# A change to a kernel

A Trainium2 kernel in Tile for eight cores. Each change is traced through the code before it is run; then its result is given, and at the end why.

## The inputs

From the reference program:

~~~python
D_MODEL = 2048
BATCH = 1
SEQ = 512
DEPTH = 1
HEAD_DIM = 128
BLOCK = 128
EPS = 1e-6
A_PATTERNS = ((128, 1), (512, 4), (2048, 16))
A_GROUPS = 3
A_HEADS_PER_GROUP = 4
A_HEADS = A_GROUPS * A_HEADS_PER_GROUP
A_OUT = A_HEADS_PER_GROUP * HEAD_DIM
B_Q_HEADS = 8
B_KV_HEADS = 2
B_WINDOW = 128
B_OUT = B_Q_HEADS * HEAD_DIM
C_HEADS = 4
C_OUT = C_HEADS * 2 * HEAD_DIM
N_MEM = 256
M_HEADS = 4
M_OUT = M_HEADS * HEAD_DIM
N_BRANCH = 4
BRANCH_WIDTHS = (A_OUT, B_OUT, C_OUT, M_OUT)
BRANCH_TOTAL = A_OUT + B_OUT + C_OUT + M_OUT
QK_A_Q, QK_A_K, QK_B_Q, QK_B_K, QK_C_Q, QK_C_K, QK_M_Q, QK_M_K = 0, 1, 2, 3, 4, 5, 6, 7
N_QK_NORMS = 8
N_LAMBDA_VECS = 4
D_IN = sum(IN_SIZES)
kernel_name = "hybrid_dilated_swa_diff_memory_gated"
_drawn_inputs = setup_float32
def setup_float32(seed: int = 0) -> dict:
    key = jax.random.key(0)
    ks = jax.random.split(key, 13)
    f = jnp.float32
    nrm = jax.random.normal
    x = nrm(ks[0], (BATCH, SEQ, D_MODEL), f)
    mem = nrm(ks[1], (BATCH, N_MEM, D_MODEL), f)
    norm_g = 1.0 + 0.02 * nrm(ks[2], (DEPTH, D_MODEL), f)
    w_in = nrm(ks[3], (DEPTH, D_MODEL, D_IN), f) * (D_MODEL ** -0.5)
    b_gate = 0.1 * nrm(ks[4], (DEPTH, N_BRANCH, D_MODEL), f)
    qk_gain = 1.0 + 0.02 * nrm(ks[5], (DEPTH, N_QK_NORMS, HEAD_DIM), f)
    sinks = 0.5 * nrm(ks[6], (DEPTH, B_Q_HEADS), f)
    lam = 0.1 * nrm(ks[7], (DEPTH, N_LAMBDA_VECS, HEAD_DIM), f)
    subln_g = 1.0 + 0.02 * nrm(ks[8], (DEPTH, 2 * HEAD_DIM), f)
    mem_norm_g = 1.0 + 0.02 * nrm(ks[9], (DEPTH, D_MODEL), f)
    w_mem_kv = nrm(ks[10], (DEPTH, D_MODEL, 2 * M_HEADS * HEAD_DIM), f) * (D_MODEL ** -0.5)
    row_scale = jnp.concatenate([jnp.full((w,), w ** -0.5, f) for w in BRANCH_WIDTHS])
    w_branch = nrm(ks[11], (DEPTH, BRANCH_TOTAL, D_MODEL), f) * row_scale[None, :, None]
    w_out = nrm(ks[12], (DEPTH, D_MODEL, D_MODEL), f) * (D_MODEL ** -0.5)
    return {"x": x, "mem": mem, "norm_g": norm_g, "w_in": w_in, "b_gate": b_gate,
            "qk_gain": qk_gain, "sinks": sinks, "lam": lam, "subln_g": subln_g,
            "mem_norm_g": mem_norm_g, "w_mem_kv": w_mem_kv, "w_branch": w_branch, "w_out": w_out}
def setup_float32(seed=0):
    import zlib
    import numpy as np
    out = dict(_drawn_inputs(seed))
    spreads = {}
    factors = {'norm_g': 5.199,
     'b_gate': 5.198,
     'qk_gain': 7.945,
     'sinks': 5.99,
     'subln_g': 8.0,
     'mem_norm_g': 8.0}
    for name, (base, spread) in spreads.items():
        noise = np.random.default_rng([zlib.crc32(name.encode()), seed]).standard_normal(out[name].shape)
        drawn = base * np.exp(spread * noise) if base else spread * noise
        out[name] = __import__('jax').numpy.asarray(drawn.astype(out[name].dtype))
    for name, factor in factors.items():
        out[name] = (out[name] * factor).astype(out[name].dtype)
    return out
def setup_inputs():
    return {k: jnp.asarray(v).astype(jnp.bfloat16) for k, v in setup_float32(0).items()}
~~~

## The kernel

This version passes the check below.

~~~python
import numpy as np
import concourse.bass as bass
from concourse import mybir
from concourse.libnrt import (
    PhysicalAddress,
    get_dma_mask_from_physical,
    logical_to_physical_core_id,
)
BF = mybir.dt.bfloat16
F16 = mybir.dt.float16
F32 = mybir.dt.float32
A = mybir.AluOpType
AF = mybir.ActivationFunctionType
AX = mybir.AxisListType
GROUPS = [list(range(8))]
D = 2048
KT = 16
EPS = 1e-6
SCALE = 128.0**-0.5
LAM_INIT = 0.2
NEG = -1e30
BIG = 3e38
OFF_AQ, OFF_AK, OFF_AV = 0, 1536, 3072
OFF_BQ, OFF_BK, OFF_BV = 4608, 5632, 5888
OFF_CQ, OFF_CK, OFF_CV = 6144, 7168, 8192
OFF_MQ = 9216
OFF_ZA, OFF_ZB, OFF_ZC, OFF_ZM = 9728, 10240, 11264, 12288
OFF_G = 12800
def input_shard_spec():
    return {}
def _tables():
    out = np.zeros((2, 128, 3072), np.float32)
    q = np.arange(128)
    for s in range(2):
        delta = 1 - 2 * s
        def seg(j, keys, own, lo):
            base = 2 * (keys[None, :] - j[:, None])
            dist = -(base + (0 if own else delta))
            return np.where((dist >= 0) & (dist <= lo), base, NEG)
        parts = []
        for lim in (1 << 20, 127):
            parts += [seg(q, np.arange(128), True, lim), seg(q, np.arange(128), False, lim)]
            parts += [seg(128 + q, np.arange(256), True, lim), seg(128 + q, np.arange(256), False, lim)]
        for u in range(2):
            parts += [seg(2 * q + u, np.arange(256), True, 128), seg(2 * q + u, np.arange(256), False, 128)]
            d4 = 4 * (q[None, :] - q[:, None])
            parts.append(np.where(d4 <= 0, d4, NEG))
            parts.append(np.where((d4 <= 0) & (d4 % 16 == 0), d4, NEG))
        out[s] = np.concatenate(parts, axis=1)
    return out
def _core_vec():
    out = np.zeros((8, 8), np.float32)
    for c in range(8):
        p, s = c // 2, c % 2
        sl = [2.0 ** (-2 * (p + 1)), 2.0 ** -(2 * p + 1), 2.0 ** -(2 * p + 2)]
        out[c, 0:3] = sl
        out[c, 3:6] = [(1 - 2 * s) * v for v in sl]
    return out
def kernel(tc, ins, outs):
    import ml_dtypes
    from contextlib import ExitStack
    nc = tc.nc
    out_d = outs[0][0]
    pid = nc.partition_id()
    p = pid // 2
    s = pid % 2
    w_in = ins["w_in"][0].rearrange("(k q) c -> q k c", q=128)
    w_mem = ins["w_mem_kv"][0].rearrange("(k q) c -> q k c", q=128)
    w_br = ins["w_branch"][0].rearrange("(k q) c -> q k c", q=128)
    w_o = ins["w_out"][0].rearrange("(k q) c -> q k c", q=128)
    x_par = ins["x"][0].rearrange("(j two) d -> two j d", two=2)
    mem = ins["mem"][0]
    tab_d = nc.inline_tensor(_tables().astype(ml_dtypes.bfloat16), name="dist_tab")
    cv_d = nc.inline_tensor(_core_vec(), name="core_vec")
    with ExitStack() as st:
        cp = st.enter_context(tc.sbuf_pool(name="cp", bufs=1))
        wp = st.enter_context(tc.sbuf_pool(name="wp", bufs=1))
        tp = st.enter_context(tc.sbuf_pool(name="tp", bufs=1))
        pp = st.enter_context(tc.psum_pool(name="pp", bufs=1))
        def ps_proj(name="pj"):
            return pp.tile([128, 512], F32, name=name, tag="pj", bufs=3)
        def ps_ss(name="ss"):
            return pp.tile([128, 512], F32, name=name, tag="ss", bufs=1)
        def ps_sc(name="sc"):
            return pp.tile([128, 512], F32, name=name, tag="sc", bufs=2)
        def ps_t(name="pt", dtype=F16):
            return pp.tile([128, 8, 128], dtype, name=name, tag="pt", bufs=1)
        def ps_o(name="po"):
            return pp.tile([128, 256], F32, name=name, tag="po", bufs=1)
        xr = [tp.tile([128, D], BF, name=f"xr{b}", tag="xr", bufs=2) for b in range(2)]
        for b, lo, hi in ((0, 0, 1024), (0, 1024, 2048), (1, 0, 2048)):
            nc.sync.dma_start(
                out=xr[b][:, lo:hi],
                in_=x_par[bass.ds(s, 1), b * 128 : b * 128 + 128, lo:hi].rearrange("o j d -> (o j) d"),
            )
        nc.scalar.preload_act_table_set("natural_log_exp_and_others")
        vrow = cp.tile([48, 128], BF, name="vrow")
        nc.sync.dma_start(out=vrow[0:16, :], in_=ins["norm_g"][0].rearrange("(k q) -> k q", q=128))
        nc.sync.dma_start(out=vrow[16:32, :], in_=ins["mem_norm_g"][0].rearrange("(k q) -> k q", q=128))
        nc.sync.dma_start(out=vrow[32:40, :], in_=ins["qk_gain"][0])
        for dt in range(2):
            nc.sync.dma_start(
                out=vrow[40 + 4 * dt : 44 + 4 * dt, :], in_=ins["b_gate"][0][:, bass.ds(pid * 256 + dt * 128, 128)]
            )
        queue = []
        def stream(out, in_, depth=2):
            ins_ = nc.sync.dma_start(out=out, in_=in_).ins
            if len(queue) >= depth:
                tc.add_manual_dep(
                    ins_,
                    queue[-depth],
                    mybir.DependencyInfo(mybir.DependencyClass.Sync, mybir.DependencyReason.DATA),
                    reason="queue depth",
                )
            queue.append(ins_.name)
        def wload(name, parts):
            t = wp.tile([128, KT, 256], BF, name=name, tag="w", bufs=6)
            c = 0
            for src, off, n in parts:
                stream(t[:, :, c : c + n], src[:, :, bass.ds(off, n)])
                c += n
            return t
        wcv = wload("wcv", [(w_in, OFF_CV + p * 256, 256)])
        wck = wload("wck", [(w_in, OFF_CK + p * 256, 256)])
        wcq = wload("wcq", [(w_in, OFF_CQ + p * 256, 256)])
        cv = cp.tile([128, 8], F32, name="cv")
        nc.sync.dma_start(out=cv[:], in_=cv_d[bass.ds(pid, 1), :].to_broadcast([128, 8]))
        wbq = wload("wbq", [(w_in, OFF_BQ + p * 256, 256)])
        wg = {}
        wg[2] = wload("wg2", [(w_in, OFF_G + 2 * D + pid * 256, 256)])
        raw = tp.tile([128, 3072], BF, name="raw", tag="raw")
        stream(raw[:], tab_d[bass.ds(s, 1), :, :].rearrange("o q f -> (o q) f"))
        lamr = tp.tile([128, 512], BF, name="lamr", tag="yo", bufs=2)
        nc.sync.dma_start(
            out=lamr[:], in_=ins["lam"][0:1, :, :].rearrange("o a b -> o (a b)").to_broadcast([128, 512])
        )
        snk16 = cp.tile([128, 2], BF, name="snk16")
        nc.sync.dma_start(out=snk16[:], in_=ins["sinks"][0:1, bass.ds(p * 2, 2)].to_broadcast([128, 2]))
        sub16 = cp.tile([128, 256], BF, name="sub16")
        nc.sync.dma_start(out=sub16[:], in_=ins["subln_g"][0:1, :].to_broadcast([128, 256]))
        wbkv = wload("wbkv", [(w_in, OFF_BK + (p // 2) * 128, 128), (w_in, OFF_BV + (p // 2) * 128, 128)])
        from concourse.masks import make_identity
        id16 = cp.tile([128, 128], F16, name="id16")
        idb = cp.tile([128, 128], BF, name="idb")
        make_identity(nc, id16[:])
        make_identity(nc, idb[:])
        ones = cp.tile([128, 128], BF, name="ones")
        nc.vector.memset(ones[:], 1.0 / 128)
        wsrc = tp.tile([128, 512], BF, name="wsrc", tag="sq", bufs=2)
        nc.vector.memset(wsrc[:], 1.0)
        wps = ps_sc("wps")
        for n in range(13):
            nc.tensor.matmul(wps[:], ones[:], wsrc[:], start=n == 0, stop=n == 12)
        epst = cp.tile([128, 1], F32, name="epst")
        nc.vector.memset(epst[:], EPS)
        hall = cp.tile([128, 2, KT, 256], F16, name="hall")
        cm = cp.tile([128, 1024], F16, name="cm")
        co = cp.tile([128, 1024], F16, name="co")
        bm = cp.tile([128, 256], F16, name="bm")
        bkv = cp.tile([128, 4, 256], F16, name="bkv")
        mm = cp.tile([128, 256], F16, name="mm")
        mo = cp.tile([128, 256], F16, name="mo")
        am_x = cp.tile([128, 512], F16, name="am_x")
        ao = cp.tile([128, 512], F16, name="ao")
        rc = wp.tile([128, 8, 512], BF, name="rc")
        rb = wp.tile([128, 8, 512], BF, name="rb")
        ra = wp.tile([128, 8, 512], BF, name="ra")
        coll = ExitStack()
        cc = coll.enter_context(
            tc.collective(
                replica_groups=GROUPS,
                shared_outs=[hall[:, 1, :, :], co[:], bkv[:], mo[:], ao[:], rc[:], rb[:], ra[:]],
                sems=8,
            )
        )
        sems = list(cc.sems)
        def pair_swap(cc, recv, dst, src, ns):
            n = None
            for arm in tc.SwitchCoreId([mybir.EngineType.Pool], n=256):
                ph = int(arm) % 128
                to = logical_to_physical_core_id(arm.logical ^ 1, arm.node_id_4, trn_type="TRN2")
                pa = PhysicalAddress.from_phys(to)
                mask = get_dma_mask_from_physical(ph, to)
                n = bin(mask).count("1") if n is None else n
                assert n == bin(mask).count("1")
                cc.remote_dma(dst, src, remote_sem=recv, pid=pa.pnc, routing_id=pa.rid, dma_engine_mask=mask)
            cc.wait_inc(recv, n, acquire=[dst], expected_ns=ns)
        def quad_gather(cc, recv, dst, src, ns):
            for arm in tc.SwitchCoreId([mybir.EngineType.Pool], n=256):
                c = arm.logical % 4
                total = 0
                for d in range(4):
                    to = logical_to_physical_core_id(arm.logical - c + d, arm.node_id_4, trn_type="TRN2")
                    pa = PhysicalAddress.from_phys(to)
                    cc.remote_dma(
                        dst[:, 2 * ((c ^ d) & 1) + c // 2, :], src, remote_sem=recv, pid=pa.pnc, routing_id=pa.rid,
                        dma_engine_mask=get_dma_mask_from_physical(int(arm) % 128, to),
                    )
                    total += bin(get_dma_mask_from_physical(to, int(arm) % 128)).count("1")
                cc.wait_inc(recv, total, acquire=[dst], expected_ns=ns)
        def all_gather(cc, recv, dst, src, pat="R q f -> S q R f"):
            inc = cc.remote_dma_broadcast_einops(dst, src, remote_sem=recv, repeat=pat)
            cc.wait_inc(recv, inc, acquire=[dst])
        vt = cp.tile([128, 48], F32, name="vt")
        vq = cp.tile([128, 8], F32, name="vq")
        bg = cp.tile([128, 8], F32, name="bg")
        def behind(ins_, first):
            tc.add_manual_dep(
                ins_.ins,
                first.ins.name,
                mybir.DependencyInfo(mybir.DependencyClass.NoSync, mybir.DependencyReason.DATA),
                reason="issue order",
            )
        def row_rstd(src, act_only=False):
            ssq = cp.tile([128, 2], F32, name="ssq", bufs=3)
            h = tp.tile([128, D], F16, name="h", tag="h", bufs=2)
            r = cp.tile([128, 1], F32, name="r", bufs=3)
            first = None
            if act_only:
                first = nc.scalar.activation(h[:], src[:], AF.Square, accum_out=r[:])
            else:
                nc.scalar.activation(h[:, 1024:2048], src[:, 1024:2048], AF.Square, accum_out=ssq[:, 0:1])
                nc.vector.tensor_tensor_reduce(
                    h[:, 0:1024], src[:, 0:1024], src[:, 0:1024], 1.0, 0.0, A.mult, A.add, ssq[:, 1:2]
                )
                nc.vector.tensor_tensor(r[:], ssq[:, 0:1], ssq[:, 1:2], A.add)
            nc.scalar.activation(r[:], r[:], AF.Ln, bias=epst[:], scale=1.0 / D)
            last = nc.scalar.activation(r[:], r[:], AF.Exp, scale=-0.5)
            return r, h, first, last
        def norm_transpose(src, rh, goff, put, after=None):
            r, h, _, last = rh
            for half in range(2):
                cols = slice(half * 1024, half * 1024 + 1024)
                one = nc.vector.tensor_scalar(h[:, cols], src[:, cols], r[:], None, A.mult)
                if after is not None:
                    behind(one, after)
            for half in range(2):
                pt = pp.tile([128, 8, 128], F16, name="xt", tag="pj", bufs=3)
                for k in range(8):
                    kk = half * 8 + k
                    nc.tensor.transpose(pt[:, k, :], h[:, kk * 128 : kk * 128 + 128], id16[:])
                nv = 5
                g0 = goff + half * 8
                dst = put(half)
                evac = nc.vector.tensor_tensor(
                    dst[:, 0:nv, :],
                    pt[:, 0:nv, :],
                    vt[:, g0 : g0 + nv].unsqueeze(2).to_broadcast([128, nv, 128]),
                    A.mult,
                )
                for k in range(nv, 8):
                    nc.scalar.activation(dst[:, k, :], pt[:, k, :], AF.Copy, scale=vt[:, g0 + k : g0 + k + 1])
            return evac
        rx = [row_rstd(xr[0]), row_rstd(xr[1], act_only=True)]
        behind(rx[1][2], rx[0][3])
        vps = ps_t("vps", BF)
        nc.tensor.transpose(vps[:, 0, 0:48], vrow[:], idb[0:48, 0:48])
        nc.vector.tensor_copy(vt[:], vps[:, 0, 0:48])
        hown = hall[:, 0, :, :]
        evac = norm_transpose(xr[0], rx[0], 0, lambda half: hall[:, 0, half * 8 : half * 8 + 8, 0:128])
        psv = ps_proj("v0")
        korder = [0, 1, 2, 3, 4, 8, 9, 10, 11, 12, 5, 6, 7, 13, 14, 15]
        for n, k in enumerate(korder):
            nc.tensor.matmul(psv[:, 0:256], hown[:, k, 0:128], wcv[:, k, :], start=n == 0, stop=n == KT - 1)
        nc.scalar.copy(cm[:, 512:768], psv[:, 0:256])
        norm_transpose(xr[1], rx[1], 0, lambda half: hall[:, 0, half * 8 : half * 8 + 8, 128:256], after=evac)
        pair_swap(cc, sems[1], hall[:, 1, :, :], hall[:, 0, :, :], 5000)
        nc.vector.tensor_scalar(vq[:], vt[:, 32:40], SCALE, None, A.mult)
        nc.vector.tensor_scalar(bg[:], vt[:, 40:48], -1.0, None, A.mult)
        tabs = cp.tile([128, 3840], F32, name="tabs")
        def build_tab(dst, src, n_own, n_oth, which):
            nc.vector.tensor_scalar(tabs[:, dst : dst + n_own], raw[:, src : src + n_own], cv[:, which : which + 1], None, A.mult)
            nc.vector.tensor_scalar(
                tabs[:, dst + n_own : dst + n_own + n_oth],
                raw[:, src + n_own : src + n_own + n_oth],
                cv[:, which : which + 1],
                cv[:, 3 + which : 4 + which],
                A.mult,
                A.add,
            )
        TC, TB, TA = 0, 768, 768 * 3
        def build_tabs_c():
            build_tab(TC, 0, 128, 128, 0)
            build_tab(TC + 256, 256, 256, 256, 0)
        def build_tabs_b():
            for i in range(2):
                build_tab(TB + 768 * i, 768, 128, 128, 1 + i)
                build_tab(TB + 768 * i + 256, 1024, 256, 256, 1 + i)
        def build_tabs_a():
            for u in range(2):
                build_tab(TA + 768 * u, 1536 + 768 * u, 256, 256, 0)
                nc.vector.tensor_scalar(
                    tabs[:, TA + 768 * u + 512 : TA + 768 * u + 768],
                    raw[:, 1536 + 768 * u + 512 : 1536 + 768 * u + 768],
                    cv[:, 0:1],
                    None,
                    A.mult,
                )
        snk = cp.tile([128, 2], F32, name="snk")
        nsnk = cp.tile([128, 2], F32, name="nsnk")
        nlam = cp.tile([128, 1], F32, name="nlam")
        subg = cp.tile([128, 256], F32, name="subg")
        def build_small():
            nc.vector.tensor_copy(snk[:], snk16[:])
            nc.vector.tensor_scalar(nsnk[:], snk16[:], -1.0, None, A.mult)
            nc.vector.tensor_scalar(subg[:], sub16[:], 1.0 - LAM_INIT, None, A.mult)
            dots = cp.tile([128, 2], F32, name="dots")
            for i in range(2):
                lj = tp.tile([128, 128], F32, name="lj", tag="sq", bufs=2)
                nc.vector.tensor_tensor_reduce(
                    lj[:], lamr[:, 256 * i : 256 * i + 128], lamr[:, 256 * i + 128 : 256 * i + 256],
                    1.0, 0.0, A.mult, A.add, dots[:, i : i + 1],
                )
            ed = cp.tile([128, 2], F32, name="ed")
            nc.scalar.activation(ed[:], dots[:], AF.Exp)
            nc.vector.scalar_tensor_tensor(nlam[:], ed[:, 1:2], -LAM_INIT, ed[:, 0:1], A.add, A.subtract)
        pending = []
        def flush():
            while pending:
                pending.pop(0)()
        def proj_t(pairs, n=256, act=None):
            act = hown if act is None else act
            ps = ps_proj()
            for i, (w, c) in enumerate(pairs):
                for k in range(KT):
                    nc.tensor.matmul(
                        ps[:, i * n : i * n + n], w[:, k, c : c + 128], act[:, k, :], start=k == 0, stop=k == KT - 1
                    )
                if i == 0:
                    flush()
            return ps
        def qk_norm(ps, n, gain, dst, then=None):
            sq = tp.tile([128, 512], BF, name="sq", bufs=2)
            nc.scalar.activation(sq[:, 0:n], ps[:, 0:n], AF.Square)
            def rest():
                ss = ps_ss()
                nc.tensor.matmul(ss[:, 0:n], ones[:], sq[:, 0:n], start=True, stop=True)
                rs = tp.tile([128, 512], F32, name="rs", bufs=2)
                nc.scalar.activation(rs[:, 0:n], ss[:, 0:n], AF.Ln, bias=epst[:])
                nc.scalar.activation(rs[:, 0:n], rs[:, 0:n], AF.Exp, scale=-0.5)
                nc.vector.scalar_tensor_tensor(dst, ps[:, 0:n], gain, rs[:, 0:n], A.mult, A.mult)
                if then is not None:
                    then()
            pending.append(rest)
        def proj_v(ps_ap, w, c, n, tok):
            for k in range(KT):
                nc.tensor.matmul(ps_ap, hown[:, k, tok], w[:, k, c : c + n], start=k == 0, stop=k == KT - 1)
            flush()
        LO, HI = slice(0, 128), slice(128, 256)
        U = [bass.DynSlice(0, 128, 2), bass.DynSlice(1, 128, 2)]
        def sigmoid(dst, ps_ap, n, bias=0.0):
            th = tp.tile([128, 512], F32, name="th", tag="rs", bufs=2)
            nc.scalar.activation(th[:, 0:n], ps_ap, AF.Exp, bias=bias, scale=-1.0)
            nc.scalar.activation(th[:, 0:n], th[:, 0:n], AF.Ln, bias=1.0)
            for d, lo, hi in dst:
                nc.scalar.activation(d, th[:, lo:hi], AF.Exp, scale=-1.0)
        def silu(dst, ps_ap, n):
            sigmoid([(dst, 0, n)], ps_ap, n)
            nc.vector.tensor_tensor(dst, dst, ps_ap, A.mult)
        gate = tp.tile([128, 4, 2, 2, 256], F16, name="gate", tag="raw")
        hflat = hall[:].rearrange("q o k t -> q k o t")
        def gates(i, dts=(0, 1)):
            for dt in dts:
                ps = ps_proj()
                for k in range(KT):
                    nc.tensor.matmul(
                        ps[:], wg[i][:, k, dt * 128 : dt * 128 + 128], hflat[:, k, :, :], start=k == 0, stop=k == KT - 1
                    )
                flush()
                sigmoid(
                    [
                        (
                            gate[:, i, dt, bass.ds(s if o == 0 else 1 - s, 1), :].rearrange("q o t -> q (o t)"),
                            o * 256,
                            o * 256 + 256,
                        )
                        for o in range(2)
                    ],
                    ps[:],
                    512,
                    bg[:, dt * 4 + i : dt * 4 + i + 1],
                )
        def scores(ps_ap, q_ap, k_ap):
            nc.tensor.matmul(ps_ap, q_ap, k_ap, start=True, stop=True)
        def small(name):
            return cp.tile([128, 1], F32, name=name, bufs=4)
        def transpose_p(pr, nch, name):
            pt = ps_t("pt")
            for c in range(nch):
                nc.tensor.transpose(pt[:, c, :], pr[:, c * 128 : c * 128 + 128], id16[:])
            pts = tp.tile([128, 6, 128], F16, name=name, tag="pts", bufs=2)
            nc.vector.tensor_copy(pts[:, 0:nch, :], pt[:, 0:nch, :])
            return pts
        def finish(y, nf, send, f0, tok):
            pt = ps_t("yt", BF)
            for c in range(nf):
                nc.tensor.transpose(pt[:, c, :], y[:, c * 128 : c * 128 + 128], idb[:])
            nc.scalar.copy(send[:, f0 : f0 + nf, tok], pt[:, 0:nf, :])
        qc = cp.tile([128, 512], F16, name="qc")
        ps = ps_proj()
        proj_v(ps[:, 0:256], wcv, 0, 256, HI)
        nc.scalar.copy(cm[:, 768:1024], ps[:, 0:256])
        ps = proj_t([(wck, 0), (wck, 128)])
        qk_norm(ps, 512, vt[:, 37:38], cm[:, 0:512], lambda: pair_swap(cc, sems[0], co[:], cm[:], 3000))
        ps = proj_t([(wcq, 0), (wcq, 128)])
        qk_norm(ps, 512, vq[:, 4:5], qc[:])
        build_small()
        build_tabs_c()
        qb = cp.tile([128, 512], F16, name="qb")
        ps = proj_t([(wbq, 0), (wbq, 128)])
        qk_norm(ps, 512, vq[:, 2:3], qb[:])
        build_tabs_b()
        build_tabs_a()
        gates(2)
        hq = tp.tile([128, KT, 128], F16, name="hq", tag="h", bufs=2)
        nc.vector.tensor_copy(hq[:], hown[:, :, bass.ds((p % 2) * 128, 128)])
        ps = proj_t([(wbkv, 0)], n=128, act=hq)
        for k in range(KT):
            nc.tensor.matmul(ps[:, 128:256], hq[:, k, :], wbkv[:, k, 128:256], start=k == 0, stop=k == KT - 1)
        qk_norm(ps, 128, vt[:, 35:36], bm[:, 0:128], lambda: quad_gather(cc, sems[2], bkv, bm[:], 3000))
        nc.scalar.copy(bm[:, 128:256], ps[:, 128:256])
        wzc = wload("wzc", [(w_in, OFF_ZC + p * 256, 256)])
        wzb = wload("wzb", [(w_in, OFF_ZB + p * 256, 256)])
        sendc = cp.tile([128, 2, 256], BF, name="sendc")
        yraw_c = []
        for tt, tok in enumerate((LO, HI)):
            nk = 128 * (tt + 1)
            prs, rds = [], []
            for c in range(2):
                sc = ps_sc()
                q_ap = qc[:, c * 256 + tt * 128 : c * 256 + tt * 128 + 128]
                scores(sc[:, 0:nk], q_ap, cm[:, c * 256 : c * 256 + nk])
                scores(sc[:, nk : 2 * nk], q_ap, co[:, c * 256 : c * 256 + nk])
                tsc = tp.tile([128, 768], F32, name="tsc", bufs=2)
                nm = small("nm")
                t0 = TC + 256 * tt
                nc.vector.tensor_tensor_reduce(
                    tsc[:, 0 : 2 * nk], sc[:, 0 : 2 * nk], tabs[:, t0 : t0 + 2 * nk], -1.0, BIG, A.add, A.min, nm[:]
                )
                pr = tp.tile([128, 768], F16, name="pr", bufs=3)
                den = small("den")
                nc.scalar.activation(pr[:, 0 : 2 * nk], tsc[:, 0 : 2 * nk], AF.Exp, bias=nm[:], scale=-1.0, accum_out=den[:])
                rd = small("rd")
                nc.vector.reciprocal(rd[:], den[:])
                prs.append(pr)
                rds.append(rd)
            lr = small("lr")
            nc.vector.tensor_tensor(lr[:], rds[1][:], nlam[:], A.mult)
            nc.vector.tensor_scalar(prs[1][:, 0 : 2 * nk], prs[1][:, 0 : 2 * nk], lr[:], None, A.mult)
            am = tp.tile([128, 512], F16, name="am", bufs=2)
            nc.vector.scalar_tensor_tensor(
                am[:, 0 : 2 * nk], prs[0][:, 0 : 2 * nk], rds[0][:], prs[1][:, 0 : 2 * nk], A.mult, A.add
            )
            nch = 2 * (tt + 1)
            pts = transpose_p(am, nch, "ptc")
            po = ps_o()
            for c in range(nch):
                src = cm if c < nch // 2 else co
                b = c % (nch // 2)
                nc.tensor.matmul(
                    po[:], pts[:, c, :], src[:, 512 + b * 256 : 768 + b * 256], start=c == 0, stop=c == nch - 1
                )
            sqc = tp.tile([128, 512], BF, name="sqc", tag="sq", bufs=2)
            ssc = small("ssc")
            nc.scalar.activation(sqc[:, 0:256], po[:], AF.Square, accum_out=ssc[:])
            rsc = small("rsc")
            nc.scalar.activation(rsc[:], ssc[:], AF.Ln, bias=epst[:], scale=1.0 / 256)
            nc.scalar.activation(rsc[:], rsc[:], AF.Exp, scale=-0.5)
            yc = tp.tile([128, 256], F32, name="yc", bufs=2)
            nc.vector.scalar_tensor_tensor(yc[:], po[:], rsc[:], subg[:], A.mult, A.mult)
            yraw_c.append(yc)
        wa0 = wload("wa0", [(w_in, OFF_AK + p * 128, 128), (w_in, OFF_AV + p * 128, 128)])
        wg[1] = wload("wg1", [(w_in, OFF_G + 1 * D + pid * 256, 256)])
        yos = []
        for tt, tok in enumerate((LO, HI)):
            ps = ps_proj()
            proj_v(ps[:, 0:256], wzc, 0, 256, tok)
            sz = tp.tile([128, 256], F32, name="sz", tag="szam", bufs=2)
            silu(sz[:], ps[:, 0:256], 256)
            yo = tp.tile([128, 512], BF, name="yo", bufs=2)
            nc.vector.tensor_tensor(yo[:, 0:256], yraw_c[tt][:], sz[:], A.mult)
            yos.append(yo)
        sendb = cp.tile([128, 2, 256], BF, name="sendb")
        szb = []
        for tt, tok in enumerate((LO, HI)):
            ps = ps_proj()
            proj_v(ps[:, 0:256], wzb, 0, 256, tok)
            sz = tp.tile([128, 256], F32, name="szb", tag="yc", bufs=2)
            silu(sz[:], ps[:, 0:256], 256)
            szb.append(sz)
        wa1 = wload("wa1", [(w_in, OFF_AK + 512 + p * 128, 128), (w_in, OFF_AK + 1024 + p * 128, 128)])
        yraw_b = []
        for tt, tok in enumerate((LO, HI)):
            nk = 128 * (tt + 1)
            nch = 2 * (tt + 1)
            yb = tp.tile([128, 256], F32, name="yb", bufs=2)
            for hh in range(2):
                sc = ps_sc()
                q_ap = qb[:, hh * 256 + tt * 128 : hh * 256 + tt * 128 + 128]
                for o in range(2):
                    scores(sc[:, o * nk : o * nk + nk], q_ap, bkv[:, 2 * o : 2 * o + tt + 1, 0:128])
                tsc = tp.tile([128, 768], F32, name="tsc", bufs=2)
                nm = small("nm")
                t0 = TB + 768 * hh + 256 * tt
                nc.vector.tensor_tensor_reduce(
                    tsc[:, 0 : 2 * nk], sc[:, 0 : 2 * nk], tabs[:, t0 : t0 + 2 * nk], -1.0, nsnk[:, hh : hh + 1], A.add, A.min, nm[:]
                )
                pr = tp.tile([128, 768], F16, name="pr", bufs=3)
                den = small("den")
                nc.scalar.activation(pr[:, 0 : 2 * nk], tsc[:, 0 : 2 * nk], AF.Exp, bias=nm[:], scale=-1.0, accum_out=den[:])
                es = small("es")
                nc.scalar.activation(es[:], snk[:, hh : hh + 1], AF.Exp, bias=nm[:])
                rd = small("rd")
                nc.vector.tensor_tensor(rd[:], den[:], es[:], A.add)
                nc.vector.reciprocal(rd[:], rd[:])
                pts = transpose_p(pr, nch, "ptb")
                po = ps_o()
                for c in range(nch):
                    b = c % (nch // 2) + 2 * (c // (nch // 2))
                    nc.tensor.matmul(
                        po[:, 0:128], pts[:, c, :], bkv[:, b, 128:256], start=c == 0, stop=c == nch - 1
                    )
                nc.vector.tensor_scalar(yb[:, hh * 128 : hh * 128 + 128], po[:, 0:128], rd[:], None, A.mult)
            yraw_b.append(yb)
        for tt, tok in enumerate((LO, HI)):
            finish(yos[tt], 2, sendc, 0, tok)
        all_gather(cc, sems[4], rc[:], sendc[:].rearrange("q f t -> q (f t)"))
        wg[0] = wload("wg0", [(w_in, OFF_G + 0 * D + pid * 256, 256)])
        qa = cp.tile([128, 3, 256], F16, name="qa")
        ka = cp.tile([128, 2, 256], F16, name="ka")
        va = cp.tile([128, 2, 256], F16, name="va")
        qm = cp.tile([128, 256], F16, name="qm")
        ps = ps_proj()
        for tt, tok in enumerate((LO, HI)):
            proj_v(ps[:, tt * 128 : tt * 128 + 128], wa0, 128, 128, tok)
        nc.scalar.copy(am_x[:, 256:512], ps[:, 0:256])
        ps = proj_t([(wa0, 0)])
        qk_norm(ps, 256, vt[:, 33:34], am_x[:, 0:256], lambda: pair_swap(cc, sems[6], ao[:], am_x[:], 3000))
        wa2 = wload("wa2", [(w_in, OFF_AQ + p * 128, 128), (w_in, OFF_AQ + 512 + p * 128, 128)])
        for tt, tok in enumerate((LO, HI)):
            yo = tp.tile([128, 256], BF, name="yob", bufs=2)
            nc.vector.tensor_tensor(yo[:], yraw_b[tt][:], szb[tt][:], A.mult)
            finish(yo, 2, sendb, 0, tok)
        all_gather(cc, sems[5], rb[:], sendb[:].rearrange("q f t -> q (f t)"))
        gates(1)
        memr = tp.tile([128, D], BF, name="memr", tag="xr", bufs=2)
        stream(memr[:], mem[bass.ds(s * 128, 128), :])
        wmem = wload("wmem", [(w_mem, p * 128, 128), (w_mem, 512 + p * 128, 128)])
        ps = proj_t([(wa1, 0), (wa1, 128)])
        qk_norm(ps, 512, vt[:, 33:34], ka[:].rearrange("q g t -> q (g t)"))
        wg[3] = wload("wg3", [(w_in, OFF_G + 3 * D + pid * 256, 256)])
        gates(0)
        wa3 = wload("wa3", [(w_in, OFF_AQ + 1024 + p * 128, 128), (w_in, OFF_MQ + p * 128, 128)])
        memT = cp.tile([128, KT, 128], F16, name="memT")
        norm_transpose(memr, row_rstd(memr), 16, lambda half: memT[:, half * 8 : half * 8 + 8, :])
        ps = proj_t([(wa2, 0), (wa2, 128)])
        qk_norm(ps, 512, vq[:, 0:1], qa[:, 0:2, :].rearrange("q g t -> q (g t)"))
        wa4 = wload("wa4", [(w_in, OFF_AV + 512 + p * 128, 128), (w_in, OFF_AV + 1024 + p * 128, 128)])
        ps = proj_t([(wmem, 0)], n=128, act=memT)
        for k in range(KT):
            nc.tensor.matmul(ps[:, 128:256], memT[:, k, :], wmem[:, k, 128:256], start=k == 0, stop=k == KT - 1)
        qk_norm(ps, 128, vt[:, 39:40], mm[:, 0:128], lambda: pair_swap(cc, sems[3], mo[:], mm[:], 3000))
        nc.scalar.copy(mm[:, 128:256], ps[:, 128:256])
        wzam = wload("wzam", [(w_in, OFF_ZA + p * 128, 128), (w_in, OFF_ZM + p * 128, 128)])
        gates(3, (0,))
        wbr = wp.tile([128, 24, 256], BF, name="wbr")
        stream(wbr[:], w_br[:, :, bass.ds(pid * 256, 256)])
        wo = wp.tile([128, KT, 256], BF, name="wo")
        stream(wo[:], w_o[:, :, bass.ds(pid * 256, 256)])
        xres = cp.tile([128, 4, 256], BF, name="xres")
        for t4 in range(4):
            nc.sync.dma_start(
                out=xres[:, t4, :],
                in_=x_par[t4 // 2, (t4 % 2) * 128 : (t4 % 2) * 128 + 128, bass.ds(pid * 256, 256)],
            )
        ps = proj_t([(wa3, 0)])
        qk_norm(ps, 256, vq[:, 0:1], qa[:, 2, :])
        ps = proj_t([(wa3, 128)])
        qk_norm(ps, 256, vq[:, 6:7], qm[:])
        for u in range(2):
            ps = ps_proj()
            proj_v(ps[:, 0:256], wa4, 0, 256, U[u])
            nc.scalar.copy(va[:, u, :], ps[:, 0:256])
        senda = cp.tile([128, 2, 256], BF, name="senda")
        for u in range(2):
            psz = ps_proj()
            proj_v(psz[:, 0:256], wzam, 0, 256, U[u])
            szam = tp.tile([128, 256], F32, name="szam", bufs=2)
            silu(szam[:], psz[:, 0:256], 256)
            yo = tp.tile([128, 512], BF, name="yo", bufs=2)
            sc = ps_sc()
            scores(sc[:, 0:128], qm[:, U[u]], mm[:, 0:128])
            scores(sc[:, 128:256], qm[:, U[u]], mo[:, 0:128])
            nm = small("nm")
            nc.vector.tensor_reduce(nm[:], sc[:, 0:256], AX.X, A.max, negate=True)
            pr = tp.tile([128, 768], F16, name="pr", bufs=3)
            den = small("den")
            nc.scalar.activation(pr[:, 0:256], sc[:, 0:256], AF.Exp, bias=nm[:], accum_out=den[:])
            rd = small("rd")
            nc.vector.reciprocal(rd[:], den[:])
            pts = transpose_p(pr, 2, "ptm")
            po = ps_o()
            nc.tensor.matmul(po[:, 0:128], pts[:, 0, :], mm[:, 128:256], start=True, stop=False)
            nc.tensor.matmul(po[:, 0:128], pts[:, 1, :], mo[:, 128:256], start=False, stop=True)
            nc.vector.scalar_tensor_tensor(yo[:, 128:256], po[:, 0:128], rd[:], szam[:, 128:256], A.mult, A.mult)
            sc = ps_sc()
            scores(sc[:, 0:256], qa[:, 0, U[u]], am_x[:, 0:256])
            scores(sc[:, 256:512], qa[:, 0, U[u]], ao[:, 0:256])
            sc2 = ps_sc()
            scores(sc2[:, 0:128], qa[:, 1, U[u]], ka[:, 0, U[u]])
            scores(sc2[:, 128:256], qa[:, 2, U[u]], ka[:, 1, U[u]])
            tsc = tp.tile([128, 768], F32, name="tsc", bufs=2)
            t0 = TA + 768 * u
            nm1 = small("nm1")
            nc.vector.tensor_tensor_reduce(
                tsc[:, 0:512], sc[:], tabs[:, t0 : t0 + 512], -1.0, BIG, A.add, A.min, nm1[:]
            )
            nm = small("nm")
            nc.vector.tensor_tensor_reduce(
                tsc[:, 512:768], sc2[:, 0:256], tabs[:, t0 + 512 : t0 + 768], -1.0, nm1[:], A.add, A.min, nm[:]
            )
            pr = tp.tile([128, 768], F16, name="pr", bufs=3)
            den = small("den")
            nc.scalar.activation(pr[:], tsc[:], AF.Exp, bias=nm[:], scale=-1.0, accum_out=den[:])
            rd = small("rd")
            nc.vector.reciprocal(rd[:], den[:])
            pts = transpose_p(pr, 6, "pta")
            po = ps_o()
            vs = [am_x[:, 256:384], am_x[:, 384:512], ao[:, 256:384], ao[:, 384:512], va[:, u, 0:128], va[:, u, 128:256]]
            for c in range(6):
                nc.tensor.matmul(po[:, 0:128], pts[:, c, :], vs[c], start=c == 0, stop=c == 5)
            nc.vector.scalar_tensor_tensor(yo[:, 0:128], po[:, 0:128], rd[:], szam[:, 0:128], A.mult, A.mult)
            finish(yo, 2, senda, 0, U[u])
        all_gather(cc, sems[7], ra[:], senda[:].rearrange("q f t -> q (f t)"))
        coll.close()
        gates(3, (1,))
        pieces = [(0, 0, 256), (1, 0, 128), (1, 128, 128)]
        mra = wp.tile([128, 8, 512], BF, name="mra", tag="w", bufs=6)
        mrb = wp.tile([128, 2, 8, 256], BF, name="mrb", tag="w", bufs=6)
        mr = [mra[:], mrb[:, 0], mrb[:, 1]]
        orv = [wp.tile([128, 2, 8, 256], BF, name=f"orv{o}", tag="w", bufs=6) for o in range(2)]
        coll2 = ExitStack()
        c2 = coll2.enter_context(
            tc.collective(
                replica_groups=GROUPS,
                shared_outs=mr + [orv[t // 2][:, t % 2, :, :] for t in range(4)],
                sems=7,
            )
        )
        sems2 = list(c2.sems)
        def e_tiles(i):
            res = []
            for q in range(4):
                if i == 0:
                    res.append((q, ra, q, 0))
                elif i == 3:
                    res.append((20 + q, ra, q, 1))
                else:
                    base, r = (4, rb) if i == 1 else (12, rc)
                    res += [(base + 2 * q, r, q, 0), (base + 2 * q + 1, r, q, 1)]
            return res
        for pc, (o, t0, nt) in enumerate(pieces):
            acc = None
            for n, i in enumerate((2, 1, 0, 3)):
                ps = ps_proj()
                et = e_tiles(i)
                for dt in range(2):
                    for j, (kt, r, q, f) in enumerate(et):
                        nc.tensor.matmul(
                            ps[:, dt * nt : dt * nt + nt],
                            wbr[:, kt, dt * 128 : dt * 128 + 128],
                            r[:, 2 * q + o, f * 256 + t0 : f * 256 + t0 + nt],
                            start=j == 0,
                            stop=j == len(et) - 1,
                        )
                m = tp.tile([128, 2, 256], F32, name="m", tag="rs" if n else "xr", bufs=2)
                nc.vector.tensor_tensor(
                    m[:, :, 0:nt],
                    gate[:, i, :, o, t0 : t0 + nt],
                    ps[:, 0 : 2 * nt].rearrange("q (d t) -> q d t", d=2),
                    A.mult,
                )
                if acc is None:
                    acc = m[:, :, 0:nt]
                elif n < 3:
                    nacc = tp.tile([128, 2, 256], F32, name="nacc", tag="xr", bufs=2)
                    nc.vector.tensor_tensor(nacc[:, :, 0:nt], acc, m[:, :, 0:nt], A.add)
                    acc = nacc[:, :, 0:nt]
                else:
                    mb = tp.tile([128, 2 * nt], BF, name="mb", tag="h", bufs=2)
                    nc.vector.tensor_tensor(mb[:].rearrange("q (d t) -> q d t", d=2), acc, m[:, :, 0:nt], A.add)
            all_gather(c2, sems2[pc], mr[pc], mb[:])
        out_par = out_d.rearrange("(j two) d -> two j d", two=2)
        for t4 in range(4):
            o, b = t4 // 2, t4 % 2
            pc, t0 = (0, b * 128) if o == 0 else (1 + b, 0)
            nt = pieces[pc][2]
            ps = ps_proj()
            for r in range(8):
                for dt in range(2):
                    nc.tensor.matmul(
                        ps[:, 0:256],
                        mr[pc][:, r, dt * nt + t0 : dt * nt + t0 + 128],
                        wo[:, 2 * r + dt, :],
                        start=r == 0 and dt == 0,
                        stop=r == 7 and dt == 1,
                    )
            ob = orv[o][:, b, 0, :]
            nc.vector.tensor_tensor(ob, ps[:, 0:256], xres[:, t4, :], A.add)
            recv = sems2[3 + t4]
            for arm in tc.SwitchCoreId([mybir.EngineType.Pool, mybir.EngineType.SP], n=256):
                rank = arm.logical % 8
                first = arm.logical - rank
                def phys(r):
                    return logical_to_physical_core_id(first + r, arm.node_id_4, trn_type="TRN2")
                to = phys(0)
                pa = PhysicalAddress.from_phys(to)
                if rank:
                    c2.remote_dma(
                        orv[o][:, b, rank, :], ob, remote_sem=recv, pid=pa.pnc, routing_id=pa.rid,
                        dma_engine_mask=get_dma_mask_from_physical(int(arm) % 128, to),
                    )
                else:
                    total = sum(bin(get_dma_mask_from_physical(phys(r), to)).count("1") for r in range(1, 8))
                    c2.wait_inc(recv, total, acquire=[orv[o][:, b, 1:8, :]])
                    nc.sync.dma_start(
                        out=out_par[o, b * 128 : b * 128 + 128, :],
                        in_=orv[o][:, b, :, :].rearrange("q r c -> q (r c)"),
                    )
        coll2.close()
~~~

## The check

Each version is built for the chip and then run in the instruction-level simulator with its race detector on. The run must end, and the outputs must be finite and agree with the reference within bounds. A version can fail by a data race, a semaphore race, a deadlock, NaN or inf, wrong values, a read of memory that it has not written, or a refusal by the build. The simulator fills memory that was never written with NaN and refuses most reads of bytes that still belong to an earlier tile. Tile gives a tile its slot at its first write; tiles of one tag take their slots in the order in which the code first writes them, while other ready work may be reordered; a deadlock over slots is found when the kernel is built. The race detector takes semaphore waits and drains, with what follows from them, as order. Queue order serves between TensorE's matmuls and transposes, except in the row-tile case below; on another engine it does not order a compute instruction's write after an earlier compute instruction's read, whatever the distance. It also counts as data races, when nothing orders them, two engines on one PSUM bank and 32-partition quadrant, reads included; two matmuls from different row tiles of one tiling mode into one bank and quadrant; and two Pool instructions in which different Q7 cores both read or both write the same 16 partitions, the cores being counted from each operand's start partition. A wait on an engine's compute instruction covers its earlier compute instructions. Most reads of SBUF or PSUM bytes last written under another tensor's name are refused, padding included.

## Change 1, to the kernel above

~~~diff
--- before.py
+++ after.py
@@ -158,7 +158,7 @@
         co = cp.tile([128, 1024], F16, name="co")
         bm = cp.tile([128, 256], F16, name="bm")
         bkv = cp.tile([128, 4, 256], F16, name="bkv")
-        mm = cp.tile([128, 256], F16, name="mm")
+        mm_ = cp.tile([128, 256], F16, name="mm")
         mo = cp.tile([128, 256], F16, name="mo")
         am_x = cp.tile([128, 512], F16, name="am_x")
         ao = cp.tile([128, 512], F16, name="ao")
@@ -359,6 +359,20 @@
             nc.vector.tensor_tensor(dst, dst, ps_ap, A.mult)
         gate = tp.tile([128, 4, 2, 2, 256], F16, name="gate", tag="raw")
         hflat = hall[:].rearrange("q o k t -> q k o t")
+        def gate_out(ps, i, dt):
+            sigmoid(
+                [
+                    (
+                        gate[:, i, dt, bass.ds(s if o == 0 else 1 - s, 1), :].rearrange("q o t -> q (o t)"),
+                        o * 256,
+                        o * 256 + 256,
+                    )
+                    for o in range(2)
+                ],
+                ps[:],
+                512,
+                bg[:, dt * 4 + i : dt * 4 + i + 1],
+            )
         def gates(i, dts=(0, 1)):
             for dt in dts:
                 ps = ps_proj()
@@ -367,19 +381,7 @@
                         ps[:], wg[i][:, k, dt * 128 : dt * 128 + 128], hflat[:, k, :, :], start=k == 0, stop=k == KT - 1
                     )
                 flush()
-                sigmoid(
-                    [
-                        (
-                            gate[:, i, dt, bass.ds(s if o == 0 else 1 - s, 1), :].rearrange("q o t -> q (o t)"),
-                            o * 256,
-                            o * 256 + 256,
-                        )
-                        for o in range(2)
-                    ],
-                    ps[:],
-                    512,
-                    bg[:, dt * 4 + i : dt * 4 + i + 1],
-                )
+                gate_out(ps, i, dt)
         def scores(ps_ap, q_ap, k_ap):
             nc.tensor.matmul(ps_ap, q_ap, k_ap, start=True, stop=True)
         def small(name):
@@ -559,10 +561,9 @@
         ps = proj_t([(wmem, 0)], n=128, act=memT)
         for k in range(KT):
             nc.tensor.matmul(ps[:, 128:256], memT[:, k, :], wmem[:, k, 128:256], start=k == 0, stop=k == KT - 1)
-        qk_norm(ps, 128, vt[:, 39:40], mm[:, 0:128], lambda: pair_swap(cc, sems[3], mo[:], mm[:], 3000))
-        nc.scalar.copy(mm[:, 128:256], ps[:, 128:256])
+        qk_norm(ps, 128, vt[:, 39:40], mm_[:, 0:128], lambda: pair_swap(cc, sems[3], mo[:], mm_[:], 3000))
+        nc.scalar.copy(mm_[:, 128:256], ps[:, 128:256])
         wzam = wload("wzam", [(w_in, OFF_ZA + p * 128, 128), (w_in, OFF_ZM + p * 128, 128)])
-        gates(3, (0,))
         wbr = wp.tile([128, 24, 256], BF, name="wbr")
         stream(wbr[:], w_br[:, :, bass.ds(pid * 256, 256)])
         wo = wp.tile([128, KT, 256], BF, name="wo")
@@ -573,67 +574,117 @@
                 out=xres[:, t4, :],
                 in_=x_par[t4 // 2, (t4 % 2) * 128 : (t4 % 2) * 128 + 128, bass.ds(pid * 256, 256)],
             )
-        ps = proj_t([(wa3, 0)])
-        qk_norm(ps, 256, vq[:, 0:1], qa[:, 2, :])
-        ps = proj_t([(wa3, 128)])
-        qk_norm(ps, 256, vq[:, 6:7], qm[:])
-        for u in range(2):
+        gates(3, (0,))
+        order = []
+        def chained(ins_):
+            if order:
+                behind(ins_, order[-1])
+            order[:] = [ins_]
+        def mm(*args, **kw):
+            chained(nc.tensor.matmul(*args, **kw))
+        def tr(*args):
+            chained(nc.tensor.transpose(*args))
+        ps3 = ps_proj()
+        for i in range(2):
+            for k in range(KT):
+                mm(ps3[:, i * 256 : i * 256 + 256], wa3[:, k, i * 128 : i * 128 + 128], hown[:, k, :], start=k == 0, stop=k == KT - 1)
+        flush()
+        sq3 = tp.tile([128, 512], BF, name="sq3", tag="sq", bufs=2)
+        nc.scalar.activation(sq3[:], ps3[:], AF.Square)
+        def av(u):
             ps = ps_proj()
-            proj_v(ps[:, 0:256], wa4, 0, 256, U[u])
+            for k in range(KT):
+                mm(ps[:, 0:256], hown[:, k, U[u]], wa4[:, k, :], start=k == 0, stop=k == KT - 1)
             nc.scalar.copy(va[:, u, :], ps[:, 0:256])
+        av(0)
+        ss3 = ps_ss()
+        mm(ss3[:], ones[:], sq3[:], start=True, stop=True)
+        rs3 = tp.tile([128, 512], F32, name="rs3", tag="rs", bufs=2)
+        nc.scalar.activation(rs3[:], ss3[:], AF.Ln, bias=epst[:])
+        nc.scalar.activation(rs3[:], rs3[:], AF.Exp, scale=-0.5)
+        nc.vector.scalar_tensor_tensor(qa[:, 2, :], ps3[:, 0:256], vq[:, 0:1], rs3[:, 0:256], A.mult, A.mult)
+        nc.vector.scalar_tensor_tensor(qm[:], ps3[:, 256:512], vq[:, 6:7], rs3[:, 256:512], A.mult, A.mult)
+        av(1)
         senda = cp.tile([128, 2, 256], BF, name="senda")
-        for u in range(2):
+        szam, prs, rds, yos = {}, {}, {}, {}
+        def zam(u):
             psz = ps_proj()
-            proj_v(psz[:, 0:256], wzam, 0, 256, U[u])
-            szam = tp.tile([128, 256], F32, name="szam", bufs=2)
-            silu(szam[:], psz[:, 0:256], 256)
-            yo = tp.tile([128, 512], BF, name="yo", bufs=2)
+            for k in range(KT):
+                mm(psz[:, 0:256], hown[:, k, U[u]], wzam[:, k, :], start=k == 0, stop=k == KT - 1)
+            szam[u] = tp.tile([128, 256], F32, name="szam", bufs=2)
+            silu(szam[u][:], psz[:, 0:256], 256)
+        def softmax_am(u):
             sc = ps_sc()
-            scores(sc[:, 0:128], qm[:, U[u]], mm[:, 0:128])
-            scores(sc[:, 128:256], qm[:, U[u]], mo[:, 0:128])
-            nm = small("nm")
-            nc.vector.tensor_reduce(nm[:], sc[:, 0:256], AX.X, A.max, negate=True)
-            pr = tp.tile([128, 768], F16, name="pr", bufs=3)
-            den = small("den")
-            nc.scalar.activation(pr[:, 0:256], sc[:, 0:256], AF.Exp, bias=nm[:], accum_out=den[:])
-            rd = small("rd")
-            nc.vector.reciprocal(rd[:], den[:])
-            pts = transpose_p(pr, 2, "ptm")
-            po = ps_o()
-            nc.tensor.matmul(po[:, 0:128], pts[:, 0, :], mm[:, 128:256], start=True, stop=False)
-            nc.tensor.matmul(po[:, 0:128], pts[:, 1, :], mo[:, 128:256], start=False, stop=True)
-            nc.vector.scalar_tensor_tensor(yo[:, 128:256], po[:, 0:128], rd[:], szam[:, 128:256], A.mult, A.mult)
-            sc = ps_sc()
-            scores(sc[:, 0:256], qa[:, 0, U[u]], am_x[:, 0:256])
-            scores(sc[:, 256:512], qa[:, 0, U[u]], ao[:, 0:256])
+            mm(sc[:, 0:256], qa[:, 0, U[u]], am_x[:, 0:256], start=True, stop=True)
+            mm(sc[:, 256:512], qa[:, 0, U[u]], ao[:, 0:256], start=True, stop=True)
             sc2 = ps_sc()
-            scores(sc2[:, 0:128], qa[:, 1, U[u]], ka[:, 0, U[u]])
-            scores(sc2[:, 128:256], qa[:, 2, U[u]], ka[:, 1, U[u]])
+            mm(sc2[:, 0:128], qa[:, 1, U[u]], ka[:, 0, U[u]], start=True, stop=True)
+            mm(sc2[:, 128:256], qa[:, 2, U[u]], ka[:, 1, U[u]], start=True, stop=True)
+            mm(sc2[:, 256:384], qm[:, U[u]], mm_[:, 0:128], start=True, stop=True)
+            mm(sc2[:, 384:512], qm[:, U[u]], mo[:, 0:128], start=True, stop=True)
             tsc = tp.tile([128, 768], F32, name="tsc", bufs=2)
             t0 = TA + 768 * u
-            nm1 = small("nm1")
+            nm1, nm, nmm = small("nm1"), small("nm"), small("nmm")
             nc.vector.tensor_tensor_reduce(
                 tsc[:, 0:512], sc[:], tabs[:, t0 : t0 + 512], -1.0, BIG, A.add, A.min, nm1[:]
             )
-            nm = small("nm")
             nc.vector.tensor_tensor_reduce(
                 tsc[:, 512:768], sc2[:, 0:256], tabs[:, t0 + 512 : t0 + 768], -1.0, nm1[:], A.add, A.min, nm[:]
             )
-            pr = tp.tile([128, 768], F16, name="pr", bufs=3)
-            den = small("den")
-            nc.scalar.activation(pr[:], tsc[:], AF.Exp, bias=nm[:], scale=-1.0, accum_out=den[:])
-            rd = small("rd")
+            nc.vector.tensor_reduce(nmm[:], sc2[:, 256:512], AX.X, A.max, negate=True)
+            pr = tp.tile([128, 1024], F16, name="pram", bufs=2)
+            den, rd = cp.tile([128, 2], F32, name="den2", bufs=2), cp.tile([128, 2], F32, name="rd2", bufs=2)
+            nc.scalar.activation(pr[:, 0:768], tsc[:], AF.Exp, bias=nm[:], scale=-1.0, accum_out=den[:, 0:1])
+            nc.scalar.activation(pr[:, 768:1024], sc2[:, 256:512], AF.Exp, bias=nmm[:], accum_out=den[:, 1:2])
             nc.vector.reciprocal(rd[:], den[:])
-            pts = transpose_p(pr, 6, "pta")
+            prs[u], rds[u] = pr, rd
+        def transpose_am(u):
+            pt = ps_t("pt")
+            for c in range(8):
+                tr(pt[:, c, :], prs[u][:, c * 128 : c * 128 + 128], id16[:])
+            pts = tp.tile([128, 8, 128], F16, name="ptam", bufs=2)
+            nc.vector.tensor_copy(pts[:, 0:4, :], pt[:, 0:4, :])
+            nc.scalar.copy(pts[:, 4:8, :], pt[:, 4:8, :])
+            prs[u] = pts
+        def values_am(u):
             po = ps_o()
             vs = [am_x[:, 256:384], am_x[:, 384:512], ao[:, 256:384], ao[:, 384:512], va[:, u, 0:128], va[:, u, 128:256]]
             for c in range(6):
-                nc.tensor.matmul(po[:, 0:128], pts[:, c, :], vs[c], start=c == 0, stop=c == 5)
-            nc.vector.scalar_tensor_tensor(yo[:, 0:128], po[:, 0:128], rd[:], szam[:, 0:128], A.mult, A.mult)
-            finish(yo, 2, senda, 0, U[u])
+                mm(po[:, 0:128], prs[u][:, c, :], vs[c], start=c == 0, stop=c == 5)
+            mm(po[:, 128:256], prs[u][:, 6, :], mm_[:, 128:256], start=True, stop=False)
+            mm(po[:, 128:256], prs[u][:, 7, :], mo[:, 128:256], start=False, stop=True)
+            yo = tp.tile([128, 512], BF, name="yo", bufs=2)
+            for i in range(2):
+                f = slice(i * 128, i * 128 + 128)
+                nc.vector.scalar_tensor_tensor(yo[:, f], po[:, f], rds[u][:, i : i + 1], szam[u][:, f], A.mult, A.mult)
+            yos[u] = yo
+        def send_am(u):
+            pt = ps_t("yt", BF)
+            for c in range(2):
+                tr(pt[:, c, :], yos[u][:, c * 128 : c * 128 + 128], idb[:])
+            nc.scalar.copy(senda[:, 0:2, U[u]], pt[:, 0:2, :])
+        psg = {}
+        def last_gate(k0, k1):
+            if k0 == 0:
+                psg[0] = ps_proj()
+            for k in range(k0, k1):
+                mm(psg[0][:], wg[3][:, k, 128:256], hflat[:, k, :, :], start=k == 0, stop=k == KT - 1)
+        zam(0)
+        softmax_am(0)
+        zam(1)
+        transpose_am(0)
+        softmax_am(1)
+        last_gate(0, 7)
+        values_am(0)
+        transpose_am(1)
+        last_gate(7, 13)
+        send_am(0)
+        values_am(1)
+        last_gate(13, 16)
+        send_am(1)
         all_gather(cc, sems[7], ra[:], senda[:].rearrange("q f t -> q (f t)"))
         coll.close()
-        gates(3, (1,))
+        gate_out(psg[0], 3, 1)
         pieces = [(0, 0, 256), (1, 0, 128), (1, 128, 128)]
         mra = wp.tile([128, 8, 512], BF, name="mra", tag="w", bufs=6)
         mrb = wp.tile([128, 2, 8, 256], BF, name="mrb", tag="w", bufs=6)
~~~

### Trace

1. Hunks in order.
   - The tile `mm` becomes the Python name `mm_`, still `name="mm"`, [128,256] F16.
   - `gate_out` is lifted out of `gates`; `gates` calls it.
   - The memory K/V block uses `mm_`; `gates(3, (0,))` moves below the `wbr`, `wo` and `xres` loads.
   - The tail is rewritten. `mm`/`tr` chain TensorE instructions through `behind`. `ps3`, `sq3`, `ss3`, `rs3` replace two `proj_t`/`qk_norm` pairs.
   - `softmax_am`, `transpose_am`, `values_am` and `send_am` replace the `u` loop, with new tags `pram`, `ptam`, `den2`, `rd2`, `nmm`.
   - `last_gate` spreads the last gate's 16 matmuls between them; `gate_out(psg[0], 3, 1)` follows `coll.close()`.

2. Name `mm`. Does any use of the tile now reach the function? The uses are the `qk_norm` destination, the `pair_swap` lambda, the copy into `mm_[:, 128:256]`, and the new score and value matmuls. All say `mm_`. `def mm` binds later in the same scope, and nothing calls it earlier. Closed.

3. Pending work. `qk_norm(ps, 128, ..., mm_[:, 0:128], ...)` appends `rest`, and `gates(3, (0,))` runs `flush()`, so `pair_swap` on `sems[3]` is emitted there, before `mo` is read. The `flush()` after `ps3` finds an empty list. One increment source and one wait remain on `sems[3]`.

4. `ps3`. Group i=0 fills columns 0:256 over k=0..15, then i=1 starts columns 256:512 in the same bank. The Trainium skill's PSUM page says a first matmul clears the written bits of the bank, not the data. Group 0 is complete by then, so its sums stand. `sq3` covers 512 columns; `ss3` is one 512-column matmul. Gains are `vq[:, 0:1]` for `qa[:, 2]` and `vq[:, 6:7]` for `qm`, as in the removed lines. Closed on values.

5. `softmax_am(0)`. `sc` takes two 256-column products. `sc2` takes 0:128, 128:256, 256:384 and 384:512, each a single start/stop matmul, so all 512 columns are written before they are read. `tsc[:, 0:768]` is filled by two reductions, with `nm1` seeding `nm`. The exponentials fill `pr[:, 0:768]` with bias `nm` and scale -1, and `pr[:, 768:1024]` with bias `nmm`, the negated maximum. Both `den` columns are written before the reciprocal. VectorE and ScalarE both read `sc2`'s bank; Tile serializes two engines on one bank of one tensor, so this is ordered.

6. `transpose_am`. Eight F16 transposes of 128 columns fill 8×128×2 = 2048 B, exactly one bank. VectorE copies chunks 0:4 and ScalarE 4:8 from that one tile, again the same-bank case that Tile orders. `prs[u]` is then rebound to `pts`, and `values_am` reads chunks 0..5 for branch A, 6 and 7 for memory. `po[:, 0:128]` is finished after c=5 before the second group starts in 128:256; data survives the clear. `rds[u][:, 0:1]` scales A and `[:, 1:2]` scales memory; indices agree.

7. Slots under the chain. Could the forced TensorE order meet a slot cycle?
   - `pj` (3): ps3, av0, av1, zam0, zam1, psg. av1's is freed by a copy, zam's by `silu`; psg needs one of three and stays held while no further `pj` tile is asked for until `gate_out`.
   - `pt` (1): pt0, pt1, yt0, yt1, the chain's own order.
   - `sc` (2): the second pair waits only on VectorE/ScalarE readers of the first.
   - `po` (1): values 0 then 1; the first is released by reads needing `szam[0]`, made earlier.
   No link points backwards. `last_gate` covers 0..6, 7..12, 13..15, start at 0 and stop at 15; its bank is its own. No deadlock here.

8. SBUF space. New per partition: `pram` 2×2048 = 4096, `ptam` 2×128×8×2 = 4096, `den2` and `rd2` 2×32 each = 128, `nmm` 4×32 = 128; 8448 B. Does a tag shrink in return? `pr` stays 768 wide with 3 buffers in the C and B loops, and `pts` keeps its [128,6,128] shape in `transpose_p`. Nothing shrinks, so the total is needed.

9. Pool `wp`: `w` 6×8192 = 49152; `rc`, `rb`, `ra` 24576; `wbr` 12288; `wo` 8192. Sum 94208.

10. Pool `tp`: `xr` 8192, `raw` (as `gate`) 8192, `yo` 2048, `sq` 2048, `h` 8192, `rs` 4096, `tsc` 6144, `pr` 4608, `am` 2048, `pts` 3072, `yc` 2048, `szam` 2048, `yb` 2048, `yob` 1024: 55808 before, 64000 after.

11. Pool `cp`: vrow 256, cv 32, snk16 32, sub16 512, id16/idb/ones 768, epst 32, hall 16384, cm and co 4096, bm 512, bkv 2048, mm and mo 1024, am_x and ao 2048, vt/vq/bg 256, ssq and r 192, tabs 15360, snk/nsnk/nlam 96, subg 1024, dots/ed 64, qc and qb 2048, three sends 3072, qa/ka/va/qm 4096, memT 4096, xres 2048, eight small tags 1024. Sum 61120 before, 61376 after.

12. Totals: before 94208 + 55808 + 61120 = 211136 B; after 94208 + 64000 + 61376 = 219584 B. The Trainium skill's SBUF page gives 224 KiB active less 16 KiB of DMA descriptor scratch, about 208 KiB = 212992 B. The earlier version sits 1856 B under that; this one is 6592 B over. All three pools are opened in one `ExitStack` and stay open together, so none lends space to another.

13. Ranking. The dataflow, chain and PSUM use trace cleanly; the riskiest access there, the split read of `pt`, is closed by Tile's same-bank order. The space excess does not depend on schedule and is met at allocation, before any run. The forecast is a refusal for lack of SBUF; the doubt left is whether the builder's exact limit is the 208 KiB figure.

Verdict before the run: the build refuses it (chance of passing: 21 in 100).

### Result

The version was refused by the build.

~~~text
ValueError: Not enough space for pool "tp" with 62.5 kb per partition, max_allocated=0 in MemoryType.SB. There was 55.90625 kb per partition left
Pool allocated at kernel.py:100
~~~

## Trying a fix

Step 12 found it. The message's 62.5 kb for "tp" is the trace's 64000 B; the 55.90625 kb left is 57248 B, so 6752 B are missing. `pram` and `ptam` add 8192 B; idle `h` and `xr` slots of 4096 B can hold them.

~~~diff
--- before.py
+++ after.py
@@ -633,5 +633,5 @@
             )
             nc.vector.tensor_reduce(nmm[:], sc2[:, 256:512], AX.X, A.max, negate=True)
-            pr = tp.tile([128, 1024], F16, name="pram", bufs=2)
+            pr = tp.tile([128, 1024], F16, name="pram", tag="h", bufs=2)
             den, rd = cp.tile([128, 2], F32, name="den2", bufs=2), cp.tile([128, 2], F32, name="rd2", bufs=2)
             nc.scalar.activation(pr[:, 0:768], tsc[:], AF.Exp, bias=nm[:], scale=-1.0, accum_out=den[:, 0:1])
@@ -643,5 +643,5 @@
             for c in range(8):
                 tr(pt[:, c, :], prs[u][:, c * 128 : c * 128 + 128], id16[:])
-            pts = tp.tile([128, 8, 128], F16, name="ptam", bufs=2)
+            pts = tp.tile([128, 8, 128], F16, name="ptam", tag="xr", bufs=2)
             nc.vector.tensor_copy(pts[:, 0:4, :], pt[:, 0:4, :])
             nc.scalar.copy(pts[:, 4:8, :], pt[:, 4:8, :])
~~~

`tp` falls by 8192 B to 55808 B, 1440 B under the 57248 B left. Each new tile is 2048 B in a 4096 B slot and is wholly written before it is read. The last earlier users, `h` and `memr` of the memory norm, end before; `mb`, `m` and `nacc` come after, so the slot order has no cycle. What remains is a fault in the rewritten tail that the refusal hid, such as one in the TensorE chain. Chance of passing: 86 in 100.

The patched version passed the check.

The pass confirms that the build accepts the patched version and that it met no race, deadlock or value fault in this check; it was not run on a chip. The patch cures the fault and keeps the whole rewrite. It gives up separate slots: `mb`, and the tiles `m` and `nacc` of tag `xr`, may now wait for the last reads of `pram` or `ptam`. Neither line was run alone.

## Why change 1 failed

Each tag's `bufs` slots, each as large as the tag's largest tile, must fit in what the pools opened before leave free. The message agrees with this: its 62.5 kb for "tp" is step 10's 64000 B, counted in that way. Before the change the tail used the existing tags `pr` and `pts`, which kept `tp` at 55808 B; a tile without a `tag` takes its own name as its tag, and `pram` and `ptam` were new names. By the arithmetic, retagging only one of the two tiles would leave 59904 B, still too much.

On a chip. The build refuses this version, so no program exists and nothing reaches a chip.

The trace in hindsight. Steps 8 to 12 decided it, and step 10's total for `tp` after the change is exact.

Step 12's two margins are right against its 212992 B, but that figure is not the room the builder had for the three pools. With its own 94208 + 61376 B for `wp` and `cp`, the message's figure for what was left gives 212832 B. Against that room the earlier version is 1696 B under and this one 6752 B over. What takes the other 160 B is not printed.

The doubt about the builder's exact limit is settled for this case: 160 B does not alter the verdict. The refusal tested none of the findings on the chain, PSUM and slots in steps 2 to 7. The patched version keeps those lines, apart from the two tags, and its pass bears the findings out for this check.

To carry over. When a rewrite opens a new tag, with or without an explicit `tag`, or raises a tag's slot count or largest tile, add up slot count times largest tile for every tag. Check whether any old tag shrinks, and compare the pools' sum with the room in bytes.
